# Re-homing the staging tile for the per-layer embedding input, and the resulting rotation of weight staging tiles over two pools in the MLP phase

A Trainium2 kernel in Tile, reviewed for correctness before it was run.

## The reference

~~~python
import math
import jax
import jax.numpy as jnp
from jax import lax
import numpy as np
D_MODEL = 1024
BATCH = 1
SEQ = 512
DEPTH = 1
HG_HEADS = 8
HG_DK = 128
HG_DV = 128
HG_WIDTH = HG_HEADS * HG_DK
HG_VWIDTH = HG_HEADS * HG_DV
HG_CHUNK = 64
NSA_HEADS = 16
NSA_KV = 4
NSA_GROUP = NSA_HEADS // NSA_KV
NSA_DH = 64
NSA_WIDTH = NSA_HEADS * NSA_DH
NSA_KVW = NSA_KV * NSA_DH
CMP_LEN = 32
CMP_STRIDE = 16
CMP_HIDDEN = 256
SEL_BLOCK = 64
SEL_TOPK = 16
WINDOW = 512
Q_BLOCK = 64
ROPE_THETA = 500000.0
ROPE_DIM = NSA_DH // 4
D_FF = 4 * D_MODEL
PLE_DIM = 256
EPS = 1e-6
NEG = -1e30
IN_SIZES = [HG_WIDTH, HG_WIDTH, HG_VWIDTH, HG_VWIDTH,
            NSA_WIDTH, 6 * NSA_KVW, 3 * NSA_HEADS,
            D_MODEL, D_MODEL]
N_IN = int(sum(IN_SIZES))
SPLIT_POINTS = [int(v) for v in np.cumsum(IN_SIZES)[:-1]]
kernel_name = "hybrid_hgrn2_nsa_sandwich_block"
def rms_norm(x, w):
    xf = x.astype(jnp.float32)
    y = xf * lax.rsqrt(jnp.mean(xf * xf, axis=-1, keepdims=True) + EPS)
    return y.astype(x.dtype) * w
def masked_softmax(s, mask):
    s = jnp.where(mask, s.astype(jnp.float32), NEG)
    pr = jax.nn.softmax(s, axis=-1)
    return jnp.where(mask, pr, 0.0)
def rope_tables(T):
    half = ROPE_DIM // 2
    inv = jnp.asarray(ROPE_THETA ** (-np.arange(half) * 2.0 / ROPE_DIM), jnp.float32)
    ang = jnp.arange(T, dtype=jnp.float32)[:, None] * inv[None, :]
    return jnp.cos(ang), jnp.sin(ang)
def apply_partial_rope(x, cos, sin):
    half = ROPE_DIM // 2
    extra = x.ndim - 3
    shp = (cos.shape[0],) + (1,) * extra + (half,)
    c = cos.reshape(shp).astype(x.dtype)
    s = sin.reshape(shp).astype(x.dtype)
    x1 = x[..., :half]
    x2 = x[..., half:ROPE_DIM]
    rest = x[..., ROPE_DIM:]
    return jnp.concatenate([x1 * c - x2 * s, x2 * c + x1 * s, rest], axis=-1)
def hgrn2_mixer(q, f_pre, i_in, g, lb, gnorm_w):
    B, T, _ = q.shape
    n = T // HG_CHUNK
    f32 = jnp.float32
    qf = jax.nn.silu(q.astype(f32)) * (HG_DK ** -0.5)
    forget = lb + (1.0 - lb) * jax.nn.sigmoid(f_pre.astype(f32))
    k = 1.0 - forget
    logf = jnp.log(forget)
    def heads(t, d):
        return t.reshape(B, n, HG_CHUNK, HG_HEADS, d).transpose(1, 0, 3, 2, 4)
    qc, kc, lc = heads(qf, HG_DK), heads(k, HG_DK), heads(logf, HG_DK)
    vc = heads(i_in.astype(f32), HG_DV)
    causal = jnp.tril(jnp.ones((HG_CHUNK, HG_CHUNK), dtype=bool))
    def step(S, inp):
        qj, kj, vj, lj = inp
        b = jnp.cumsum(lj, axis=2)
        o_inter = jnp.einsum('bhtk,bhkv->bhtv', qj * jnp.exp(b), S)
        rel = b[:, :, :, None, :] - b[:, :, None, :, :]
        decay = jnp.exp(jnp.where(causal[:, :, None], rel, -jnp.inf))
        A = jnp.einsum('bhtk,bhsk,bhtsk->bhts', qj, kj, decay)
        o = o_inter + jnp.einsum('bhts,bhsv->bhtv', A, vj)
        b_last = b[:, :, -1:, :]
        S = jnp.exp(b_last[:, :, 0, :, None]) * S + jnp.einsum(
            'bhsk,bhsv->bhkv', kj * jnp.exp(b_last - b), vj)
        return S, o
    S0 = jnp.zeros((B, HG_HEADS, HG_DK, HG_DV), f32)
    _, o = lax.scan(step, S0, (qc, kc, vc, lc))
    o = o.transpose(1, 0, 3, 2, 4).reshape(B, T, HG_HEADS, HG_DV)
    gh = g.astype(f32).reshape(B, T, HG_HEADS, HG_DV)
    o = rms_norm(o, gnorm_w.astype(f32)) * jax.nn.silu(gh)
    return o.reshape(B, T, HG_VWIDTH).astype(q.dtype)
def nsa_mixer(q, kc, vc, ks, vs, kw, vw, gates, pe_k, pe_v, wk1, wk2, wv1, wv2):
    B, T, _ = q.shape
    G, R, Dh = NSA_KV, NSA_GROUP, NSA_DH
    scale = Dh ** -0.5
    cos, sin = rope_tables(T)
    q = q.reshape(B, T, G, R, Dh) * scale
    q_rot = apply_partial_rope(q, cos, sin)
    kvh = lambda t: t.reshape(B, T, G, Dh)
    ks = apply_partial_rope(kvh(ks), cos, sin)
    kw = apply_partial_rope(kvh(kw), cos, sin)
    n_cmp = (T - CMP_LEN) // CMP_STRIDE + 1
    blk_idx = np.arange(n_cmp)[:, None] * CMP_STRIDE + np.arange(CMP_LEN)[None, :]
    cmp_end = blk_idx[:, -1]
    def compress(t, pe, w1, w2):
        blocks = kvh(t)[:, blk_idx] + pe[:, None, :]
        flat = blocks.transpose(0, 1, 3, 2, 4).reshape(B, n_cmp, G, CMP_LEN * Dh)
        out = jax.nn.gelu(flat @ w1) @ w2
        return out.transpose(0, 2, 1, 3)
    k_cmp = compress(kc, pe_k, wk1, wk2)
    v_cmp = compress(vc, pe_v, wv1, wv2)
    n_sel = T // SEL_BLOCK
    top = min(SEL_TOPK, n_sel)
    sel_start = np.arange(n_sel) * SEL_BLOCK
    overlap = jnp.asarray(((blk_idx[:, :1] < sel_start[None, :] + SEL_BLOCK)
                           & (cmp_end[:, None] >= sel_start[None, :])).astype(np.float32))
    ks_blocks = ks.transpose(0, 2, 1, 3).reshape(B, G, n_sel, SEL_BLOCK * Dh)
    vs_blocks = kvh(vs).transpose(0, 2, 1, 3).reshape(B, G, n_sel, SEL_BLOCK * Dh)
    sel_ids = jnp.arange(n_sel)
    pad = ((0, 0), (0, 0), (WINDOW, 0), (0, 0))
    kw_pad = jnp.pad(kw.transpose(0, 2, 1, 3), pad)
    vw_pad = jnp.pad(kvh(vw).transpose(0, 2, 1, 3), pad)
    q_all = q.transpose(0, 2, 3, 1, 4)
    qr_all = q_rot.transpose(0, 2, 3, 1, 4)
    def block(c):
        s0 = c * Q_BLOCK
        t_pos = s0 + jnp.arange(Q_BLOCK)
        qb = lax.dynamic_slice_in_dim(q_all, s0, Q_BLOCK, axis=3)
        qr = lax.dynamic_slice_in_dim(qr_all, s0, Q_BLOCK, axis=3)
        s = jnp.einsum('bgrqd,bgnd->bgrqn', qb, k_cmp)
        p_cmp = masked_softmax(s, cmp_end[None, :] <= t_pos[:, None])
        o_cmp = jnp.einsum('bgrqn,bgnd->bgrqd', p_cmp, v_cmp)
        imp = jnp.einsum('bgrqn,ns->bgqs', p_cmp, overlap)
        cur = t_pos // SEL_BLOCK
        forced = ((sel_ids[None, :] == 0) | (sel_ids[None, :] == cur[:, None])
                  | (sel_ids[None, :] == cur[:, None] - 1))
        causal_blk = sel_ids[None, :] * SEL_BLOCK <= t_pos[:, None]
        imp = jnp.where(forced, jnp.inf, imp)
        imp = jnp.where(causal_blk, imp, -jnp.inf)
        _, idx = lax.top_k(imp, top)
        flat_idx = idx.reshape(B, G, Q_BLOCK * top, 1)
        kg = jnp.take_along_axis(ks_blocks, flat_idx, axis=2).reshape(
            B, G, Q_BLOCK, top * SEL_BLOCK, Dh)
        vg = jnp.take_along_axis(vs_blocks, flat_idx, axis=2).reshape(
            B, G, Q_BLOCK, top * SEL_BLOCK, Dh)
        key_pos = (idx[..., None] * SEL_BLOCK + jnp.arange(SEL_BLOCK)).reshape(
            B, G, Q_BLOCK, top * SEL_BLOCK)
        m_sel = (key_pos <= t_pos[None, None, :, None])[:, :, None]
        s = jnp.einsum('bgrqd,bgqkd->bgrqk', qr, kg)
        o_sel = jnp.einsum('bgrqk,bgqkd->bgrqd', masked_softmax(s, m_sel), vg)
        kwb = lax.dynamic_slice_in_dim(kw_pad, s0, WINDOW + Q_BLOCK, axis=2)
        vwb = lax.dynamic_slice_in_dim(vw_pad, s0, WINDOW + Q_BLOCK, axis=2)
        wpos = s0 - WINDOW + jnp.arange(WINDOW + Q_BLOCK)
        diff = t_pos[:, None] - wpos[None, :]
        m_win = (diff >= 0) & (diff < WINDOW) & (wpos[None, :] >= 0)
        s = jnp.einsum('bgrqd,bgkd->bgrqk', qr, kwb)
        o_win = jnp.einsum('bgrqk,bgkd->bgrqd', masked_softmax(s, m_win), vwb)
        return o_cmp, o_sel, o_win
    o_cmp, o_sel, o_win = lax.map(block, jnp.arange(T // Q_BLOCK))
    to_bthd = lambda o: o.transpose(1, 0, 4, 2, 3, 5).reshape(B, T, NSA_HEADS, Dh)
    gt = jax.nn.sigmoid(gates.astype(jnp.float32)).reshape(B, T, 3, NSA_HEADS, 1)
    out = (gt[:, :, 0] * to_bthd(o_cmp) + gt[:, :, 1] * to_bthd(o_sel)
           + gt[:, :, 2] * to_bthd(o_win))
    return out.reshape(B, T, NSA_WIDTH).astype(q.dtype)
def setup_inputs(seed: int = 0) -> dict:
    key = jax.random.key(seed)
    k = jax.random.split(key, 24)
    f32 = jnp.float32
    nrm = lambda kk, shape, sc: jax.random.normal(kk, shape, f32) * sc
    gain = lambda kk, n: 1.0 + 0.05 * jax.random.normal(kk, (DEPTH, n), f32)
    return {
        "x": nrm(k[0], (BATCH, SEQ, D_MODEL), 1.0),
        "p": nrm(k[1], (DEPTH, BATCH, SEQ, PLE_DIM), 1.0),
        "w_in": nrm(k[2], (DEPTH, D_MODEL, N_IN), D_MODEL ** -0.5),
        "w_branch_a": nrm(k[3], (DEPTH, HG_VWIDTH, D_MODEL), HG_VWIDTH ** -0.5),
        "w_branch_b": nrm(k[4], (DEPTH, NSA_WIDTH, D_MODEL), NSA_WIDTH ** -0.5),
        "w_out": nrm(k[5], (DEPTH, D_MODEL, D_MODEL), D_MODEL ** -0.5),
        "norm_pre_mix": gain(k[6], D_MODEL),
        "norm_post_mix": gain(k[7], D_MODEL),
        "norm_pre_mlp": gain(k[8], D_MODEL),
        "norm_post_mlp": gain(k[9], D_MODEL),
        "hg_lb_logits": nrm(k[10], (DEPTH + 1, HG_WIDTH), 0.5),
        "hg_gnorm": gain(k[11], HG_DV),
        "cmp_pe_k": nrm(k[12], (DEPTH, CMP_LEN, NSA_DH), 0.1),
        "cmp_pe_v": nrm(k[13], (DEPTH, CMP_LEN, NSA_DH), 0.1),
        "cmp_wk1": nrm(k[14], (DEPTH, CMP_LEN * NSA_DH, CMP_HIDDEN), (CMP_LEN * NSA_DH) ** -0.5),
        "cmp_wk2": nrm(k[15], (DEPTH, CMP_HIDDEN, NSA_DH), CMP_HIDDEN ** -0.5),
        "cmp_wv1": nrm(k[16], (DEPTH, CMP_LEN * NSA_DH, CMP_HIDDEN), (CMP_LEN * NSA_DH) ** -0.5),
        "cmp_wv2": nrm(k[17], (DEPTH, CMP_HIDDEN, NSA_DH), CMP_HIDDEN ** -0.5),
        "w_up": nrm(k[18], (DEPTH, D_MODEL, D_FF), D_MODEL ** -0.5),
        "w_down": nrm(k[19], (DEPTH, D_FF, D_MODEL), D_FF ** -0.5),
        "w_ple": nrm(k[20], (DEPTH, PLE_DIM, D_MODEL), PLE_DIM ** -0.5),
        "w_ple_gate": nrm(k[21], (DEPTH, D_MODEL, D_MODEL), D_MODEL ** -0.5),
        "norm_ple": gain(k[22], D_MODEL),
    }
def reference(x, p, w_in, w_branch_a, w_branch_b, w_out, norm_pre_mix, norm_post_mix,
              norm_pre_mlp, norm_post_mlp, hg_lb_logits, hg_gnorm, cmp_pe_k, cmp_pe_v,
              cmp_wk1, cmp_wk2, cmp_wv1, cmp_wv2, w_up, w_down, w_ple, w_ple_gate,
              norm_ple):
    lower_bounds = jnp.cumsum(jax.nn.softmax(hg_lb_logits.astype(jnp.float32), axis=0), axis=0)
    h = x
    for i in range(DEPTH):
        u = rms_norm(h, norm_pre_mix[i])
        proj = u @ w_in[i]
        hq, hf, hi, hg, nq, nkv, ngate, ga, gb = jnp.split(proj, SPLIT_POINTS, axis=-1)
        kc, vc, ks, vs, kw, vw = jnp.split(nkv, 6, axis=-1)
        y_a = hgrn2_mixer(hq, hf, hi, hg, lower_bounds[i], hg_gnorm[i])
        y_b = nsa_mixer(nq, kc, vc, ks, vs, kw, vw, ngate, cmp_pe_k[i], cmp_pe_v[i],
                        cmp_wk1[i], cmp_wk2[i], cmp_wv1[i], cmp_wv2[i])
        merged = (jax.nn.sigmoid(ga) * (y_a @ w_branch_a[i])
                  + jax.nn.sigmoid(gb) * (y_b @ w_branch_b[i]))
        h = h + rms_norm(merged @ w_out[i], norm_post_mix[i])
        v = rms_norm(h, norm_pre_mlp[i])
        ff = jnp.square(jax.nn.relu(v @ w_up[i])) @ w_down[i]
        h = h + rms_norm(ff, norm_post_mlp[i])
        e = (p[i] @ w_ple[i]) * jax.nn.sigmoid(h @ w_ple_gate[i])
        h = h + rms_norm(e, norm_ple[i])
    return h
_drawn_inputs = setup_inputs
def setup_inputs(seed=0):
    import zlib
    import numpy as np
    out = dict(_drawn_inputs(seed))
    spreads = {}
    factors = {'cmp_pe_k': 8.0}
    for name, (base, spread) in spreads.items():
        noise = np.random.default_rng([zlib.crc32(name.encode()), seed]).standard_normal(out[name].shape)
        drawn = base * np.exp(spread * noise) if base else spread * noise
        out[name] = jnp.asarray(drawn.astype(out[name].dtype))
    for name, factor in factors.items():
        out[name] = (out[name] * factor).astype(out[name].dtype)
    return out
~~~

## The kernel before

This version deadlocked:

~~~text
DeadlockException: Deadlock detected!
Tile raw_10047 (needed by I-10048, InstTensorTensor from kernel.py::940) is waiting for a slot of tag 'raw' (without tag= or offset=, a tile's tag is its name) of pool 'wts' (bufs=2); all of that tag's slots are held by raw_10005, raw_9648.
If the tiles on a line above must be live at the same time, raise bufs= for their tag or give some of them another tag.
  line 1074, in kernel: with _tile.TileContext(nc, schedule_with_timeline_sim=True) as tc:
~~~

Parts that the change does not touch are left out, as marked.

~~~python
from contextlib import ExitStack
import concourse.bass as bass
import concourse.tile as tile
from concourse import mybir
from concourse._compat import with_exitstack
FT = mybir.dt.float32
FR = mybir.dt.float32r
BF = mybir.dt.bfloat16
U8 = mybir.dt.uint8
AF = mybir.ActivationFunctionType
OP = mybir.AluOpType
AX = mybir.AxisListType
PSUM = bass.MemoryType.PSUM
DRAM = bass.MemoryType.DRAM
T = 512
D = 1024
NT = 4
NK = 8
EPS = 1e-6
HG = 8
C_KC, C_VC, C_KS, C_VS, C_KW, C_VW = (5120 + 256 * i for i in range(6))
C_NQ, C_GATE, C_GA, C_GB = 4096, 6656, 6704, 7728
@with_exitstack
def hybrid_layer(ctx: ExitStack, tc: tile.TileContext, x, p, w_in, w_branch_a, w_branch_b, w_out,
# ... lines 25 to 34 left out
    const = ctx.enter_context(tc.tile_pool(name="const", bufs=1))
    wpool = [tc.alloc_tile_pool(name="wts", bufs=3, side="right")]
    scr = ctx.enter_context(tc.tile_pool(name="scr", bufs=1, space=DRAM))
# ... lines 38 to 41 left out
    ident = const.tile([128, 128], FT, name="ident")
    identr = const.tile([128, 128], FR, name="identr")
    identb = const.tile([128, 128], BF, name="identb")
    half = const.tile([128, 4], FT, name="half")
# ... lines 46 to 52 left out
    def spread(scale=1.0):
        n = len(rec)
        for i, ins in enumerate(rec):
            pos = i / n * scale * marks[-1][1] if marks else 0
            after = next((a for a, w in marks if w >= pos), None)
            if after is not None and i:
                tc.add_manual_dep(ins, after.name, mybir.DependencyInfo(
# ... lines 60 to 69 left out
    RAWS, PAIRS = (2, 4), (3, 3)
# ... lines 71 to 74 left out
    def raw_tile():
        i, pl = w_pool("raw")
        return pl.tile([128, 1024], FT, name="raw", tag="raw", bufs=RAWS[i])
    def pair_of(src, a, b):
        i, pl = w_pool("pair")
        hi, lo = (pl.tile([128, 1024], FR, name=n, tag=n, bufs=PAIRS[i])[:, :a * b].rearrange(
# ... lines 81 to 83 left out
    def weights(parts, shape):
        a, b = shape
        raw = raw_tile()[:, :a * b].rearrange("p (a b) -> p a b", a=a)
        for src, (p0, p1), (a0, a1), (c0, c1) in parts:
            sp.dma_start(raw[p0:p1, a0:a1, c0:c1], src)
# ... lines 89 to 91 left out
    def job_t(w, c0, mov, psp, m=128):
        hi, lo = w_simple(w, 0, NK, c0, m)
        ps = psp.tile([128, 512], FT, name="ps", tag="main")
# ... lines 95 to 97 left out
    def job_n(chunks, stat, psp, evac):
        for t in range(NT):
            ps = psp.tile([128, 512], FT, name="ps", tag="main")
# ... lines 101 to 120 left out
    def rstd(dst, ss, eps, pool_):
        m = pool_.tile(list(ss.shape), FT, name="ms", tag="ms")
        dve.tensor_scalar(m, ss, 1.0 / D, eps, op0=OP.mult, op1=OP.add)
        pool.tensor_tensor(dst, m, half[:, :ss.shape[1]], op=OP.pow)
    def transpose4(psp, srcs, tag="tr"):
        ps = psp.tile([128, 512], FT, name="tr", tag=tag)
# ... lines 127 to 129 left out
    ut_pool = tc.alloc_tile_pool(name="ut", reuse_waits="tile", bufs=1)
    uh = ut_pool.tile([128, NK, 512], FR, name="uh")
    ul = ut_pool.tile([128, NK, 512], FR, name="ul")
    mainp = tc.alloc_tile_pool(name="mainp", reuse_waits="tile", bufs=2, space=PSUM)
    with tc.tile_pool(name="pre", reuse_waits="tile", bufs=2) as pre, \
            tc.tile_pool(name="prep", reuse_waits="tile", bufs=2, space=PSUM) as prep:
        xs = [pre.tile([128, D], FT, name="xt", bufs=4) for _ in range(NT)]
        wrow = pre.tile([1, D], FT, name="wrow", bufs=1)
        ones = pre.tile([1, 128], FT, name="ones", bufs=1)
# ... lines 139 to 147 left out
        wps = prep.tile([128, D], FT, name="wps", bufs=1)
# ... lines 149 to 151 left out
        for t in range(NT):
            sq = pre.tile([128, D], FT, name="sq")
            ss = pre.tile([128, 1], FT, name="ss")
            rs = pre.tile([128, 1], FT, name="rs")
            act.activation(sq, xs[t], AF.Square, accum_out=ss)
            rstd(rs, ss, EPS, pre)
            un = pre.tile([128, D], FT, name="un")
# ... lines 159 to 164 left out
    gA_d = scr.tile([8, 128, 512], FT, name="gA_d")
    gB_d = scr.tile([8, 128, 512], FT, name="gB_d")
    yh_d = scr.tile([128, 8, 512], FT, name="yh_d")
    yl_d = scr.tile([128, 8, 512], FT, name="yl_d")
    def gate_tanh(c0, dst, pl, m0, m1):
        for m in range(m0, m1):
            pb = job_t(w_in, c0 + m * 128, (uh, ul), mainp)
            tg = pl.tile([128, 512], FT, name="gt", tag="gt")
            act.activation(tg, pb, AF.Tanh, scale=0.5)
            act.dma_start(dst[m], tg)
    ns_keep = tc.alloc_tile_pool(name="nsk", reuse_waits="tile", bufs=1, side="right")
    bd = ns_keep.tile([128, 4, 64], FT, name="bd")
    pool.memset(bd, 0.0)
    vch = ns_keep.tile([128, 4, 128], FR, name="vch")
    gate = ns_keep.tile([128, NT, 48], FT, name="gate")
    cmask = ns_keep.tile([128, NT, 32], FT, name="cmask")
    sp.dma_start(cmask, c_cmask.rearrange("(t p) n -> p t n", p=128))
    valid = ns_keep.tile([128, NT], FT, name="valid")
    dve.memset(valid, 1.0)
    dve.tensor_scalar(valid[:, 0:1], cmask[:, 0, 0:1], 0.0, None, op0=OP.is_equal)
    rope = ns_keep.tile([128, NT, 32], FT, name="rope")
    sp.dma_start(rope, c_rope.rearrange("(t p) n -> p t n", p=128))
    causal = ns_keep.tile([128, 128], BF, name="causal")
    cf = ns_keep.tile([128, 128], FT, name="cf")
    sp.dma_start(cf, c_causal)
    dve.tensor_copy(causal, cf)
    hgc = tc.alloc_tile_pool(name="hgc", bufs=1)
    cp = tc.alloc_tile_pool(name="cp", reuse_waits="tile", bufs=1)
    prp = tc.alloc_tile_pool(name="prp", reuse_waits="tile", bufs=2, space=PSUM)
    def main_ps():
        return mainp.tile([128, 512], FT, name="ps", tag="main")
    def cmp_ps():
        return prp.tile([128, 512], FT, name="cps", tag="cp")
    pets = []
    for b in range(2):
        pet = cp.tile([128, 16], FT, name=f"pet{b}")
        pen = cp.tile([16, 128], FT, name="pen")
# ... lines 202 to 206 left out
    def cmp_load(b):
        kcd = [cp.tile([128, 512], FT, name=f"kcd{g}", bufs=2) for g in range(4)]
# ... lines 209 to 215 left out
    def cmp_core(b, kcd):
        pet = pets[b]
        ph = cmp_ps()
        for a in range(2):
            xh = cp.tile([128, 8, 4, 32], FR, name="xh", bufs=2)
            xl = cp.tile([128, 8, 4, 32], FR, name="xl", bufs=2)
            for g in range(4):
                xf = cp.tile([128, 8, 32], FT, name="xf", bufs=2)
# ... lines 224 to 228 left out
            for c in range(2):
                hi, lo = w_simple(cmp_w1[b], (2 * a + c) * 512, 4, 0, 256)
                for k in range(4):
                    J = 4 * c + k
# ... lines 233 to 236 left out
    def cmp_out(b, ph):
        hx = cp.tile([128, 256], FT, name="hx")
        act.copy(hx, ph[:, :256])
        ht = cp.tile([128, 256], FT, name="ht")
# ... lines 241 to 248 left out
        hT = cp.tile([128, 2, 128], FT, name="hT")
        act.copy(hT, pt[:, :256].rearrange("p (a b) -> p a b", a=2))
        w2 = cp.tile([128, 2, 128], FT, name="w2")
# ... lines 252 to 262 left out
        else:
# ... lines 264 to 267 left out
            vc = cp.tile([32, 4, 64], FT, name="vc")
# ... lines 269 to 272 left out
    ns = tc.alloc_tile_pool(name="ns", reuse_waits="tile", bufs=2, side="right")
    def rope_apply(xn, t, H):
# ... lines 275 to 277 left out
        a = ns.tile([128, H, 16], FT, name="ra", tag=f"ra{H}")
        b = ns.tile([128, H, 16], FT, name="rb", tag=f"rb{H}")
# ... lines 280 to 285 left out
    def tr_r(srcs):
        ps = trp[0].tile([128, 512], FR, name="trr", tag=trp[1])
# ... lines 288 to 291 left out
    def kv_job(pr, ck, cv, kdst, vdst, chunks=None):
        KH, KL, V = [], [], vdst
        st = ns.tile([128, 2, NT, 2, 128], FR, name="stage", bufs=1)
        hn, ln = st[:, 0], st[:, 1]
        def evac(t, ps):
            kn = ns.tile([128, 2, 64], FT, name="knat")
# ... lines 298 to 321 left out
    def q_main(g):
        qsn = ns.tile([128, NT, 4, 128], FR, name="stage", bufs=1)
        qn = ns.tile([128, NT, 256], FT, name="qn", bufs=1)
# ... lines 325 to 340 left out
    def q_rest(qsn, qn):
        qs = [ns.tile([128, 512], FR, name="qs", tag="qs", bufs=8) for _ in range(4)]
# ... lines 343 to 349 left out
        for i in range(2):
            ps = trp[0].tile([128, 512], FT, name="trq", tag=trp[1])
# ... lines 352 to 354 left out
            qq = ns.tile([128, 512], FT, name="qt", bufs=2)
# ... lines 356 to 358 left out
    def cmp_soft(g, qt):
        pc = trp[0].tile([128, 512], FT, name="pc", tag=trp[1])
# ... lines 361 to 365 left out
        sc = ns.tile([128, NT, 4, 32], FT, name="sc")
# ... lines 367 to 369 left out
        mx = ns.tile([128, 16], FT, name="cmx")
# ... lines 371 to 373 left out
        sm = ns.tile([128, 16], FT, name="csm")
        dve.tensor_reduce(sm, s3, axis=AX.X, op=OP.add)
        rc = ns.tile([128, 16], FT, name="crc")
# ... lines 377 to 381 left out
    def cmp_probs(sc):
        chl = []
        for t in range(NT):
            pct = trp[0].tile([128, 512], FT, name="pct", tag=trp[1])
# ... lines 386 to 388 left out
            if t % 2 == 0:
                chl.append(ns.tile([128, 512], FR, name="chl", bufs=4))
# ... lines 391 to 394 left out
    def attend(g, qs, chl, kvs):
        P2, j = divmod(g, 2)
        def scores(t, br):
            KH, KL, V = kvs[br]
            q, nk = slice(t * 128, t * 128 + 128), (t + 1) * 128
            Ps, sums = [], at.tile([128, 4], FT, name="sums", bufs=4)
            for h in range(4):
                ps = nsp.tile([128, 512], FT, name="ps_s", tag="sc")
# ... lines 403 to 405 left out
                nm = at.tile([128, 1], FT, name="nm", bufs=6)
                dve.tensor_reduce(nm, ps[:, :nk], axis=AX.X, op=OP.max, negate=True)
                pt = at.tile([128, 512], FT, name="P", bufs=8)
                act.activation(pt[:, :nk], ps[:, :nk], AF.Exp, bias=nm, accum_out=sums[:, h:h + 1])
                Ps.append(pt)
            r = at.tile([128, 4], FT, name="r", bufs=4)
# ... lines 412 to 420 left out
        def values(t, br, Ps, py):
            V = kvs[br][2]
            for kt in range(t + 1):
                ps = transpose4(nsp, [Ps[h][:, kt * 128:kt * 128 + 128] for h in range(4)])
                hi = at.tile([128, 512], FR, name="pth")
                lo = at.tile([128, 512], FR, name="ptl")
# ... lines 427 to 429 left out
        def store(t, py):
            q = slice(t * 128, t * 128 + 128)
            a, b = slice(j * 64, j * 64 + 64), slice(64 - j * 64, 128 - j * 64)
            tmp = at.tile([128, 512], FT, name="ytmp", bufs=1)
            act.activation(tmp[a], py[b], AF.Copy, scale=0.5)
            dve.scalar_tensor_tensor(tmp[a], py[a], 0.5, tmp[a], op0=OP.mult, op1=OP.add)
            yh = at.tile([128, 512], FR, name="yh", bufs=1)
            yl = at.tile([128, 512], FR, name="yl", bufs=1)
# ... lines 438 to 445 left out
        for i, (t, br) in enumerate(steps):
            nxt = scores(*steps[i + 1]) if i + 1 < len(steps) else None
            if br == 0:
                py = nsp.tile([128, 512], FT, name="py", tag="py")
# ... lines 450 to 460 left out
    def ks_tiles():
        return [[ns.tile([128, 512], FR, name="kt", bufs=8) for _ in range(4)] for _ in range(2)]
    def kv_tiles(pl):
        return ([[pl.tile([128, 512], FR, name="kt", bufs=8) for _ in range(4)] for _ in range(2)],
                [[pl.tile([128, 4, 128], FR, name="V", bufs=4) for _ in range(2)] for _ in range(2)])
# ... lines 466 to 468 left out
    gp = tc.alloc_tile_pool(name="gp", reuse_waits="tile", bufs=2)
    k0 = kv(0, 0, first_chunks)
    kcd = cmp_load(0)
    lbl = cp.tile([16, 128], FT, name="lbl")
# ... lines 473 to 475 left out
    lbt = cp.tile([128, 16], FT, name="lbt")
    dve.tensor_copy(lbt, lbp[:, :16])
    lbd = cp.tile([128, 8], FT, name="lbd")
    dve.tensor_sub(lbd, lbt[:, 0:8], lbt[:, 8:16])
    act.activation(lbd, lbd, AF.Tanh, scale=0.5)
    lba = hgc.tile([128, 8], FT, name="lba")
    lbb = hgc.tile([128, 8], FT, name="lbb")
    lbn = hgc.tile([128, 8], FT, name="lbn")
# ... lines 484 to 486 left out
    masks = hgc.tile([128, 576], U8, name="masks")
    maskf = cp.tile([128, 576], FT, name="maskf")
    sp.dma_start(maskf, c_masks)
    dve.tensor_copy(masks, maskf)
    gnr = hgc.tile([128, 128], FT, name="gnr")
# ... lines 492 to 508 left out
    kv2 = tc.alloc_tile_pool(name="kv2", reuse_waits="tile", bufs=1)
    kv_dst.append(kv_tiles(kv2))
    trp[:] = [mainp, "main"]
    nsp = tc.alloc_tile_pool(name="nsp", reuse_waits="tile", bufs=2, space=PSUM)
    at = gp = tc.alloc_tile_pool(name="at", reuse_waits="tile", bufs=2, side="right")
# ... lines 514 to 572 left out
    yb_hi = tc.alloc_tile_pool(name="ybh", reuse_waits="tile", bufs=1, side="right")
    ybh = yb_hi.tile([128, 8, 512], FR, name="ybh", tag="yh")
    yt_pool = tc.alloc_tile_pool(name="yt", reuse_waits="tile", bufs=1, side="right")
    yah = yt_pool.tile([128, 8, 512], FR, name="yah")
    yal = yt_pool.tile([128, 8, 512], FR, name="yal")
    hg = tc.alloc_tile_pool(name="hg", reuse_waits="tile", bufs=2)
    hgp = tc.alloc_tile_pool(name="hgp", reuse_waits="tile", bufs=2, space=PSUM)
    ATs = []
    for i in range(2):
        at = hg.tile([128, 4, 128], FT, name=f"at{i}", bufs=1)
# ... lines 583 to 586 left out
    def hgrn_main(pr):
        v = hg.tile([128, NT, 256], FT, name="v")
        job_n(n_chunks(w_in, [(2048 + pr * 256, 256)]), (uh, ul), mainp,
              lambda t, ps: act.copy(v[:, t], ps))
        g2 = hg.tile([128, NT, 256], FT, name="g2")
        def evac_g(t, ps):
            tg = hg.tile([128, 256], FT, name="tg")
# ... lines 594 to 600 left out
        for j in range(2):
            h = 2 * pr + j
            pf = job_t(w_in, 1024 + h * 128, (uh, ul), mainp)
            th = hg.tile([128, 512], FT, name="th")
            act.activation(th, pf, AF.Tanh, scale=0.5)
            f = hg.tile([128, 512], FT, name="f", bufs=4)
            dve.tensor_scalar(f, th, lba[:, h:h + 1], lbb[:, h:h + 1], op0=OP.mult, op1=OP.add)
            ks = hg.tile([128, 512], FT, name="ks", bufs=4)
            dve.tensor_scalar(ks, th, lbn[:, h:h + 1], lba[:, h:h + 1], op0=OP.mult, op1=OP.add)
            pq = job_t(w_in, h * 128, (uh, ul), mainp)
            tq = hg.tile([128, 512], FT, name="tq")
            act.activation(tq, pq, AF.Tanh, scale=0.5)
            qa = hg.tile([128, 4, 192], FT, name="qa", bufs=4)
# ... lines 614 to 616 left out
            qp = hg.tile([128, 512], FT, name="qp", bufs=4)
# ... lines 618 to 622 left out
    def hgrn_head(h, f, ks, qa, qp, v, g2):
        j = h % 2
        at = ATs[j]
        def products(mov):
            ps = hgp.tile([128, 4, 256], FT, name="lev", tag="lev", bufs=2)
# ... lines 628 to 639 left out
                dve.copy_predicated(at, masks[:, None, 0:128].to_broadcast([128, 4, 128]),
                                    ps[:, :, 0:128])
                place(1, masks[:, 128:192], ps[:, :, 128:192])
            elif b < 32:
                o = 192 if b == 2 else 384
                for i, w in enumerate((b, 2 * b, 2 * b)):
                    place(w, masks[:, o + 64 * i:o + 64 * i + 64], ps[:, :, 64 * i:64 * i + 64])
            else:
                for s0 in (0, 64):
                    act.copy(at[s0:s0 + 32, :, s0 + 32:s0 + 64], ps[s0:s0 + 32, :, s0 // 2:s0 // 2 + 32])
                act.copy(at[32:64, :, 64:128], ps[32:64, :, 64:128])
                act.copy(at[0:32, :, 64:128], ps[0:32, :, 128:192])
        prev = 1, products(qa)
        tv = f.rearrange("p (n two) -> p n two", two=2)
        qv, kf = qp.rearrange("p (n two) -> p n two", two=2), ks.rearrange("p (n two) -> p n two", two=2)
        dve.tensor_mul(qv[:, :, 1], qv[:, :, 1], tv[:, :, 0])
        dve.tensor_mul(kf[:, :, 0], kf[:, :, 0], tv[:, :, 1])
        tot = hg.tile([128, 256], FT, name="tot1")
        dve.tensor_mul(tot, tv[:, :, 0], tv[:, :, 1])
        yield True
        for b in (2, 8, 32):
            n = 128 // b
            mov = hg.tile([128, 4, 192], FT, name="mov", bufs=3)
            t4 = tot.rearrange("p (n four) -> p n four", four=4)
            tc4 = tot.rearrange("p (c n four) -> p c n four", c=4, four=4)
            act.copy(mov[:, :, 0:64].rearrange("p c (n b) -> p c n b", b=b), second(qp, b))
            qv = qp.rearrange("p (n two b) -> p n two b", two=2, b=b)[:, :, 1, :]
            tv = tot.rearrange("p (n two) -> p n two", two=2)
            dve.tensor_mul(qv, qv, tv[:, :, 0:1].to_broadcast([128, 2 * n, b]))
            qh = second(qp, 2 * b)
            m2, m3 = (mov[:, :, o:o + 64].rearrange("p c (n b) -> p c n b", b=2 * b) for o in (64, 128))
            act.copy(m2, qh)
            shape = [128, 4, n // 4, 2 * b]
            dve.tensor_mul(m3, qh, tc4[:, :, :, 1:2].to_broadcast(shape))
            dve.tensor_mul(qh, m3, tc4[:, :, :, 0:1].to_broadcast(shape))
            ps = products(mov)
            sf = hg.tile([128, n, 3], FT, name=f"sf{b}")
            act.copy(sf[:, :, 2], t4[:, :, 3])
            dve.tensor_mul(sf[:, :, 1], t4[:, :, 2], t4[:, :, 3])
            dve.tensor_mul(sf[:, :, 0], t4[:, :, 1], sf[:, :, 1])
            nt = hg.tile([128, n], FT, name=f"tot{b}")
            dve.tensor_mul(nt, t4[:, :, 0], sf[:, :, 0])
            kq = ks.rearrange("p (n four b) -> p n four b", four=4, b=b)[:, :, 0:3, :]
            dve.tensor_mul(kq, kq, sf[:, :, :, None].to_broadcast([128, n, 3, b]))
            tot = nt
            place_all(*prev)
            prev = b, ps
            yield True
        place_all(*prev)
        pk = hgp.tile([128, 512], FT, name="pk", tag="misc")
        for c in range(3):
            pe.transpose(pk[:, c * 128:c * 128 + 128], ks[:, c * 128:c * 128 + 128], ident)
        yield True
        kn = hg.tile([128, 384], FT, name="kn", bufs=1)
        act.copy(kn, pk[:, :384])
        vj = v[:, :, j * 128:(j + 1) * 128]
        pu = hgp.tile([128, 512], FT, name="pu", tag="misc")
        for c in range(3):
            m = pe.matmul(pu[:, c * 128:c * 128 + 128], kn[:, c * 128:c * 128 + 128], vj[:, c],
                          start=True, stop=True)
        mark(m, 1.5)
        yield True
        S = hg.tile([128, 3, 128], FT, name="S")
        act.copy(S[:, 0], pu[:, 0:128])
        for c in range(1, 3):
            dve.scalar_tensor_tensor(S[:, c], S[:, c - 1], tot[:, c:c + 1],
                                     pu[:, c * 128:c * 128 + 128], op0=OP.mult, op1=OP.add)
        po = hgp.tile([128, 512], FT, name="po", tag="misc")
        for c in range(4):
            s = slice(c * 128, c * 128 + 128)
            m = pe.matmul(po[:, s], at[:, c], vj[:, c], start=True, stop=(c == 0))
            if c:
                m = pe.matmul(po[:, s], qp[:, s], S[:, c - 1], start=False, stop=True)
        mark(m, 1.5)
        yield True
        sq = hg.tile([128, 512], FT, name="hsq", bufs=1)
        act.activation(sq, po, AF.Square)
        ss = hg.tile([128, 4], FT, name="ss")
        dve.tensor_reduce(ss, sq.rearrange("p (c d) -> p c d", c=4), axis=AX.X, op=OP.add)
        ms = hg.tile([128, 4], FT, name="hms")
        dve.tensor_scalar(ms, ss, 1.0 / 128, EPS * 512.0, op0=OP.mult, op1=OP.add)
        rs = hg.tile([128, 4], FT, name="hrs")
        pool.tensor_tensor(rs, ms, half, op=OP.pow)
        yield True
        y = hg.tile([128, 4, 128], FT, name="y", bufs=1)
        for c in range(4):
            dve.scalar_tensor_tensor(y[:, c], po[:, c * 128:c * 128 + 128], rs[:, c:c + 1],
                                     g2[:, c, j * 128:j * 128 + 128], op0=OP.mult, op1=OP.mult)
        yield True
        py = transpose4(hgp, [y[:, c] for c in range(4)], tag="misc")
        split(yah[:, h], yal[:, h], py)
    for pr in range(4):
        heads, v, g2 = hgrn_main(pr)
        rec.clear()
        marks.clear()
        if pr == 1:
            for k in range(8):
                sp.dma_start(ybh[:, k].bitcast(FT), yh_d[:, k])
        live = [hgrn_head(2 * pr + j, *heads[j], v, g2) for j in range(2)]
        while live:
            live = [g for g in live if next(g, None) is not None]
    gate_tanh(C_GA, gA_d, hg, 3, 8)
    spread(1)
    hgp.release()
    hg.release()
    hgc.release()
    ut_pool.release()
    hpool = tc.alloc_tile_pool(name="hp", reuse_waits="tile", bufs=1)
    facc = hpool.tile([128, NT, D], FT, name="facc")
    h1_d = scr.tile([NT, 128, D], FT, name="h1_d")
    pw_d = scr.tile([NT, 128, D], FT, name="pw_d")
    wty = tc.alloc_tile_pool(name="wty", reuse_waits="tile", bufs=3)
    mg = tc.alloc_tile_pool(name="mg", reuse_waits="tile", bufs=1)
    mgh = mg.tile([128, 8, 512], FR, name="mgh")
    mgl = mg.tile([128, 8, 512], FR, name="mgl")
    yb_pool = tc.alloc_tile_pool(name="yb", reuse_waits="tile", bufs=1)
    ybl = yb_pool.tile([128, 8, 512], FR, name="ybl", tag="yl")
    wb = w_branch_b.rearrange("(a j k p) c -> j p a k c", a=2, j=2, p=64)
    def weights_b(m):
        return weights([(wb[j, :, a, :, m * 128:(m + 1) * 128], (j * 64, j * 64 + 64),
                         (4 * a, 4 * a + 4), (0, 128)) for j in range(2) for a in range(2)], (8, 128))
    with tc.tile_pool(name="mm", reuse_waits="tile", bufs=2, side="right") as mm:
        def weights_a(m):
            return w_simple(w_branch_a, 0, NK, m * 128, 128)
        steps = [(0, m) for m in range(2)]
        for m in range(8):
            steps += [(1, m)] + ([(0, m + 2)] if m + 2 < 8 else [])
        ahead = [weights_a(m) for m in range(2)]
        ahead.append(weights_b(0))
        wpool.append(wty)
        turn["raw"], turn["pair"] = [0, 1, 1], [0, 1]
        for k in range(8):
            sp.dma_start(ybl[:, k].bitcast(FT), yl_d[:, k])
        gated = {}
        for br, m in steps:
            g = mm.tile([128, 512], FT, name="tab"[:1] + "ab"[br], bufs=4 if br == 0 else 2)
            pool.dma_start(g, (gA_d, gB_d)[br][m])
            w = ahead.pop(0) if ahead else (weights_a, weights_b)[br](m)
            ps = mainp.tile([128, 512], FT, name="ps", tag="main")
            y = ((yah, yal), (ybh, ybl))[br]
            for k in range(NK):
                mm3(ps, w[0][:, k], w[1][:, k], y[0][:, k], y[1][:, k], k == 0, k == NK - 1)
            dve.scalar_tensor_tensor(g, g, 1.0, ps, op0=OP.add, op1=OP.mult)
            gated[br, m] = g
            if br:
                a = gated[0, m]
                dve.tensor_add(a, a, g)
                split(mgh[:, m], mgl[:, m], a)
    mainp.release()
    yt_pool.release()
    yb_hi.release()
    yb_pool.release()
    tp = ctx.enter_context(tc.tile_pool(name="tp", reuse_waits="tile", bufs=2, space=PSUM))
    af = tc.alloc_tile_pool(name="af", reuse_waits="tile", bufs=1, side="right")
    A11, A12, A22, S1, S2, S3, S4 = (
        tuple(af.tile([128, 4, 256], FR, name=f"{n}{e}") for e in "hl")
        for n in ("a11", "a12", "a22", "s1", "s2", "s3", "s4"))
    def row(pool_, w, name, r=None):
        r = pool_.tile([128, D], FT, name=name, bufs=1) if r is None else r
        pool.dma_start(r, row_bcast(w, D))
        return r
    def to_t(src, t, hi, lo):
        for g in range(2):
            ps = transpose4(tp, [src[:, (4 * g + i) * 128:(4 * g + i + 1) * 128] for i in range(4)])
            s = (slice(None), slice(4 * g, 4 * g + 4), slice(t * 128, t * 128 + 128))
            split(hi[s], lo[s], ps.rearrange("p (k t) -> p k t", k=4))
    def proj_n(w, stat, nk, evac):
        for c in range(2):
            ch = [w_simple(w, kk * 128, 2, c * 512, 512) for kk in range(0, nk, 2)]
            for t in range(NT):
                ps = tp.tile([128, 512], FT, name="acc", tag="acc", bufs=3)
                s = slice(t * 128, t * 128 + 128)
                for k in range(nk):
                    hi, lo = ch[k // 2]
                    pe.matmul(ps, stat[0][:, k, s], hi[:, k % 2], start=(k == 0), stop=False)
                    pe.matmul(ps, stat[0][:, k, s], lo[:, k % 2], start=False, stop=False)
                    pe.matmul(ps, stat[1][:, k, s], hi[:, k % 2], start=False, stop=(k == nk - 1))
                evac(c, t, ps)
    def halves(ap):
        return [ap[:, 0:512], ap[:, 512:1024]]
    def sumsq(pl, src, dst):
        sq = pl.tile([128, 512], FT, name="sqs", bufs=1)
        act.activation(sq, src, AF.Square, accum_out=dst)
    def rms(pl, ss, eps):
        a = pl.tile([128, 1], FT, name="rsa")
        b = pl.tile([128, 1], FT, name="rsb")
        r = pl.tile([128, 1], FT, name="rsr")
        dve.tensor_scalar(a, ss[:, 0:1], 1.0 / D, eps, op0=OP.mult, op1=OP.add)
        dve.scalar_tensor_tensor(b, ss[:, 1:2], 1.0 / D, a, op0=OP.mult, op1=OP.add)
        pool.tensor_tensor(r, b, half[:, 0:1], op=OP.pow)
        return r
    def residual(pl, zws, ss, eps, base, dst):
        r = rms(pl, ss, eps)
        for z, b, d in zip(zws, halves(base), halves(dst)):
            dve.scalar_tensor_tensor(d, z, r, b, op0=OP.mult, op1=OP.add)
    with tc.tile_pool(name="wo", reuse_waits="tile", bufs=2, side="right") as wo:
        pn = raw_tile().rearrange("p (t c) -> p t c", t=NT)
        sp.dma_start(pn, p.rearrange("(t q) c -> q t c", q=128))
        pth = wo.tile([128, 2, 512], FR, name="pth", bufs=1)
        ptl = wo.tile([128, 2, 512], FR, name="ptl", bufs=1)
        for i in range(2):
            ps = transpose4(tp, [pn[:, t, i * 128:(i + 1) * 128] for t in range(NT)])
            split(pth[:, i], ptl[:, i], ps)
        w_post = row(wo, norm_post_mix, "w_post")
        w_pre = row(wo, norm_pre_mlp, "w_pre")
        sss = [wo.tile([128, 2], FT, name="ssz", bufs=4) for _ in range(NT)]
        def evac_o(c, t, ps):
            sumsq(wo, ps, sss[t][:, c:c + 1])
            zw = halves(facc[:, t])[c]
            dve.tensor_mul(zw, ps, halves(w_post)[c])
            if c == 0:
                return
            xt = wo.tile([128, D], FT, name="xt")
            pool.dma_start(xt, x[t * 128:(t + 1) * 128])
            residual(wo, halves(facc[:, t]), sss[t], 4 * EPS, xt, xt)
            s2 = wo.tile([128, 2], FT, name="ssh")
            for i, hh in enumerate(halves(xt)):
                sumsq(wo, hh, s2[:, i:i + 1])
            r = rms(wo, s2, EPS)
            vn = facc[:, t]
            for hh, w, d in zip(halves(xt), halves(w_pre), halves(vn)):
                dve.scalar_tensor_tensor(d, hh, r, w, op0=OP.mult, op1=OP.mult)
            sp.dma_start(h1_d[t], xt)
            to_forms(vn, t)
        def to_forms(vn, t):
            s = (slice(None), slice(None), slice(t % 2 * 128, t % 2 * 128 + 128))
            def into(form, src):
                split(form[0][s], form[1][s], src)
            ps = [transpose4(tp, [vn[:, (4 * g + i) * 128:(4 * g + i + 1) * 128] for i in range(4)])
                  .rearrange("p (k t) -> p k t", k=4) for g in range(2)]
            f0, f1 = (facc[:, t, g * 512:g * 512 + 512].rearrange("p (k t) -> p k t", k=4)
                      for g in range(2))
            if t < 2:
                for form, q, f in ((A11, ps[0], f0), (A12, ps[1], f1)):
                    into(form, q)
                    act.copy(f, q)
                return
            g0, g1 = (facc[:, t - 2, g * 512:g * 512 + 512].rearrange("p (k t) -> p k t", k=4)
                      for g in range(2))
            act.copy(f0, ps[0])
            dve.tensor_add(f1, f0, ps[1])
            into(A22, ps[1])
            dve.tensor_sub(f0, g0, f0)
            dve.tensor_sub(g0, f1, g0)
            into(S2, g0)
            into(S3, f0)
            into(S1, f1)
            dve.tensor_sub(g1, g1, g0)
            into(S4, g1)
        proj_n(w_out, (mgh, mgl), NK, evac_o)
        def evac_p(c, t, ps):
            e = wo.tile([128, 512], FT, name="pe")
            act.copy(e, ps)
            sp.dma_start(pw_d[t, :, c * 512:c * 512 + 512], e)
        proj_n(w_ple, (pth, ptl), 2, evac_p)
    mg.release()
    ff = tc.alloc_tile_pool(name="ff", reuse_waits="tile", bufs=2)
    w_post2 = row(ff, norm_post_mlp, "w_post2")
    ssf = [ff.tile([128, 2], FT, name=f"ssf{t}", bufs=1) for t in range(NT)]
    fbuf = {}
    def product(ps, wt, form, first, last=False):
        for c in range(2):
            for k in range(4):
                f, e = first and c == 0 and k == 0, last and k == 3
                cs = slice(c * 128, c * 128 + 128)
                for n, (l, r) in enumerate(((wt[0], form[0]), (wt[0], form[1]), (wt[1], form[0]))):
                    pe.matmul(ps[:, c], l[:, k, cs], r[:, k], start=f and n == 0,
                              stop=e and n == 2, skip_group_check=True)
    def finish(src, g, ch, th):
        r = ff.tile([128, 2, 256], FT, name="r")
        act.activation(r, src, AF.Relu)
        act.activation(r, r, AF.Square)
        d = (slice(None), slice(2 * ch, 2 * ch + 2), slice(256 * th, 256 * th + 256))
        split(fbuf[g][0][d], fbuf[g][1][d], r)
    def up_group(g):
        fbuf[g] = [ff.tile([128, 4, 512], FR, name=f"f{e}") for e in "hl"]
        def block(i, j):
            raw = raw_tile().rearrange("p (a b) -> p a b", a=4)
            sp.dma_start(raw, k_rows(w_up, i * 512, 4, g * 512 + j * 256, 256))
            return raw
        def bank(tag, bufs):
            return tp.tile([128, 512], FT, name=tag, tag=tag, bufs=bufs).rearrange(
                "p (c t) -> p c t", c=2)
        def side(src):
            d = ff.tile([128, 2, 256], FT, name="side", bufs=4)
            act.copy(d, src)
            return d
        b11 = block(0, 0)
        X = bank("up", 3)
        product(X, pair_of(b11, 4, 256), A11, True)
        m1 = side(X)
        yield
        b21 = block(1, 0)
        Z = bank("tr", 2)
        product(Z, pair_of(b21, 4, 256), A12, True, True)
        dve.tensor_add(m1, m1, Z)
        finish(m1, g, 0, 0)
        b12, b22 = block(0, 1), block(1, 1)
        dve.tensor_sub(b11, b12, b11)
        t2 = raw_tile().rearrange("p (a b) -> p a b", a=4)
        dve.tensor_sub(t2, b22, b11)
        product(X, pair_of(t2, 4, 256), S2, False)
        u2 = side(X)
        dve.tensor_sub(b12, b22, b12)
        Y = bank("up", 3)
        product(Y, pair_of(b12, 4, 256), S3, True)
        product(X, pair_of(b11, 4, 256), S1, False)
        w = side(X)
        dve.tensor_add(w, w, Y)
        finish(w, g, 1, 1)
        yield
        product(X, pair_of(b22, 4, 256), S4, False, True)
        finish(X, g, 1, 0)
        dve.tensor_sub(b21, b21, t2)
        product(Y, pair_of(b21, 4, 256), A22, False, True)
        dve.tensor_add(u2, u2, Y)
        finish(u2, g, 0, 1)
        yield
    groups = [up_group(g) for g in range(8)]
    steps = [(0, 1)]
    for g in range(8):
        steps += [(g, 2)] + ([(g + 1, 1)] if g < 7 else []) + [(g, 3)]
    done = {}
    def up_to(g):
        while done.get(g) != 3:
            i, n = steps.pop(0)
            next(groups[i])
            done[i] = n
    def down(qd, evac):
        w = w_down[qd * 1024:(qd + 1) * 1024]
        for c in range(2):
            ch = [w_simple(w, kk * 128, 2, c * 512, 512) for kk in range(0, NK, 2)]
            for t in range(NT):
                ps = tp.tile([128, 512], FT, name="acc", tag="acc", bufs=3)
                s = slice(t * 128, t * 128 + 128)
                for k in range(NK):
                    hi, lo = ch[k // 2]
                    fh, fl = fbuf[2 * qd + k // 4]
                    pe.matmul(ps, fh[:, k % 4, s], hi[:, k % 2], start=(k == 0), stop=False)
                    pe.matmul(ps, fh[:, k % 4, s], lo[:, k % 2], start=False, stop=False)
                    pe.matmul(ps, fl[:, k % 4, s], hi[:, k % 2], start=False, stop=(k == NK - 1))
                evac(c, t, ps)
    for qd in range(3):
        up_to(2 * qd + 1)
        def evac_d(c, t, ps, qd=qd):
            d = facc[:, t, c * 512:c * 512 + 512]
            if qd == 0:
                act.copy(d, ps)
            else:
                dve.tensor_add(d, ps, d)
        down(qd, evac_d)
    up_to(7)
    af.release()
    endp = tc.alloc_tile_pool(name="endp", reuse_waits="tile", bufs=1, side="right")
    vh2 = endp.tile([128, NK, 512], FR, name="vh2")
    vl2 = endp.tile([128, NK, 512], FR, name="vl2")
    pw = endp.tile([128, NT, D], FT, name="pw")
    w_pl = row(endp, norm_ple, "w_pl")
    def evac_d3(c, t, ps):
        d = facc[:, t, c * 512:c * 512 + 512]
        dve.tensor_add(d, ps, d)
        sumsq(ff, d, ssf[t][:, c:c + 1])
        dve.tensor_mul(d, d, halves(w_post2)[c])
        if c == 1:
            h1 = endp.tile([128, D], FT, name="h1", bufs=2)
            sp.dma_start(h1, h1_d[t])
            residual(ff, halves(facc[:, t]), ssf[t], EPS, h1, facc[:, t])
            to_t(facc[:, t], t, vh2, vl2)
    for t in range(NT):
        sp.dma_start(pw[:, t], pw_d[t])
    sse = [ff.tile([128, 2], FT, name="sse", bufs=4) for _ in range(NT)]
    down(3, evac_d3)
    rest = ff.tile([128, 4, 512], FT, name="rest", tag="fh")
    tgs = ff.tile([128, 4, 512], FT, name="tgs", tag="fl")
    def evac_e(c, t, ps):
        tg = tgs[:, t % 2]
        act.activation(tg, ps, AF.Tanh, scale=0.5)
        d = pw[:, t, c * 512:c * 512 + 512]
        dve.scalar_tensor_tensor(d, tg, 1.0, d, op0=OP.add, op1=OP.mult)
        sumsq(ff, d, sse[t][:, c:c + 1])
        z = rest[:, 2 * (t % 2) + c]
        if c == 0:
            z = d
        dve.tensor_mul(z, d, halves(w_pl)[c])
        if c == 1:
            r = rms(ff, sse[t], 4 * EPS)
            for i, zz in enumerate((pw[:, t, 0:512], z)):
                o = rest[:, 2 * (t % 2) + i]
                dve.scalar_tensor_tensor(o, zz, r, halves(facc[:, t])[i], op0=OP.mult, op1=OP.add)
                sp.dma_start(out[t * 128:(t + 1) * 128, i * 512:i * 512 + 512], o)
    proj_n(w_ple_gate, (vh2, vl2), NK, evac_e)
    endp.release()
    ff.release()
# ... lines 1033 to 1035 left out
_INS = ['x', 'p', 'w_in', 'w_branch_a', 'w_branch_b', 'w_out', 'norm_pre_mix', 'norm_post_mix',
# ... lines 1037 to 1060 left out
def kernel(**inputs):
# ... lines 1062 to 1068 left out
    for name, a in [(n, inputs[n]) for n in _INS] + list(_constants().items()):
        a = _np.ascontiguousarray(a)
        arrays[f"in_{name}_dram"] = a
        args.append(nc.dram_tensor(f"in_{name}_dram", a.shape, _mybir.dt.from_np(a.dtype), kind="ExternalInput").ap())
    args.append(nc.dram_tensor("out_0_dram", (1, T, D), _mybir.dt.float32, kind="ExternalOutput").ap())
# ... lines 1074 to 1078 left out
~~~

## The change

The previous version ran out of `raw` staging slots while the MLP's Winograd-style up projection was being scheduled. The change loads `p` into a tile of the `wo` pool under the existing tag `xt`, which has the same shape as the later `xt` tiles, so it no longer uses a `raw` tile. This costs no extra SBUF. It also moves every later `raw` tile one place along the `[0, 1, 1]` rotation between `wts` (2 slots) and `wty` (4 slots).

~~~diff
--- before.py
+++ after.py
@@ -832,9 +832,9 @@
         r = rms(pl, ss, eps)
         for z, b, d in zip(zws, halves(base), halves(dst)):
             dve.scalar_tensor_tensor(d, z, r, b, op0=OP.mult, op1=OP.add)
     with tc.tile_pool(name="wo", reuse_waits="tile", bufs=2, side="right") as wo:
-        pn = raw_tile().rearrange("p (t c) -> p t c", t=NT)
+        pn = wo.tile([128, D], FT, name="xt").rearrange("p (t c) -> p t c", t=NT)
         sp.dma_start(pn, p.rearrange("(t q) c -> q t c", q=128))
         pth = wo.tile([128, 2, 512], FR, name="pth", bufs=1)
         ptl = wo.tile([128, 2, 512], FR, name="ptl", bufs=1)
         for i in range(2):
~~~

## The check

The check is the build for the chip, then a run in the instruction-level simulator with its race detector on. The run must end, and the outputs must be finite and agree with the reference within bounds. The ways it can end:

A. it passes
B. a data race: two accesses to the same memory (SBUF, PSUM or DRAM) that nothing orders, a PSUM bank conflict among them
C. a semaphore race: a wait that different increments can meet, or an increment or clear that is not ordered with a wait and can change what the wait sees
D. deadlock or hang: instructions wait on each other for ever, whether the build finds the cycle, the simulator stops, or the run times out
E. NaN or inf turns up in an output or on the way
F. wrong values: finite, but they differ from the reference by more than the check allows
G. a read of memory that was never written or still holds another tile's data, or an access out of bounds
H. the build refuses the kernel: no space, an operand or instruction that the hardware rules do not allow, or a check of the builder such as low-precision accumulation
I. the chip stops the program with an error

## The review, before the run

**Where the old deadlock sat.** Line 940 is `dve.tensor_sub(t2, b22, b11)`. Counting one id per tile and per instruction gives 42 ids from `b21` to `t2`, which matches 10005 to 10047. It gives 357 ids from `b11` to `b21` across `(g-1, 3)` and a `down`, which matches 9648 to 10005. So `b11`, `b21` and `t2` of an even group (2, 4 or 6) all fell in `wts`, which has two slots. Neither holder can be freed before `t2` is written: `b11` is still to be paired for S1, and `b21 - t2` needs `t2` itself.

**Raw rotation, recounted.** Number the `raw` tiles from the reset of `turn`.
- The merge loop takes 13 (16 steps less 3 in `ahead`).
- The old `pn` is number 13, `w_out` takes 14..21, and `w_ple` takes 22 and 23.
- Group 0 takes 24..28, group 1 takes 29..33, and `b11` of group 2 is 34.
- `down(0)` takes 35..42, then `b21`, `b12`, `b22`, `t2` of group 2 are 43..46.

The numbers 34, 43 and 46 are all 1 mod 3. That agrees with the message and fixes the phase even though `w_pool` is not shown. A pair of groups plus a `down` takes 18 tiles, which is 0 mod 3, so the pattern repeats.

**After the change.** Everything after the merge loop moves by one, so `wts` now gets old numbers that are 2 mod 3.
- Even group: `b12` is in `wts`; `b11`, `b21`, `b22`, `t2` are in `wty`. That is four live tiles in four slots.
- Odd group: `b11`, `b22` are in `wts` (two of two); `b21`, `b12`, `t2` are in `wty`.
- The next even `b11` (in `wty`) is requested before `(g, 3)`. By then `b12` has been paired, so `b21`, `t2` and the new `b11` make three.
- The next odd `b11` (in `wts`) meets at most `b12`, which is freed by its own pairing in step 2.
- During `down`, `wty` holds one early `b11` and has three slots left, while `wts` is free. The final `down(3)` and `w_ple_gate` hold no early block.

The even group has no spare `wty` slot, so this is the place that deserves the least trust. Older tenants of those slots free themselves without needing the new tile.

**The `xt` tag.** `wo` has `bufs=2`, and `pn` and the four `xt` tiles have the same bytes. `pn` is released after its eight transposes, which need only `tr` banks and the splits to `pth`/`ptl`. `xt` for t=0 takes the second slot, and t=1 waits for `pn`. No `evac_o` result feeds those transposes, so there is no cycle. Tile orders the overwriting DMA after the PE reads. The view `[128, 4, 256]` is the same as before, and `sp.dma_start(pn, ...)` fills it whole.

**Other slots.**
- Pair turns are unchanged because `pn` never used a pair. `down` holds four pairs, two in each pool of three.
- `fh`/`fl` have two slots. `fbuf[2]` is created before `down(0)` but first written in `(2, 2)`, after `down(0)`.
- `up` has three banks: X and Y of one group plus X of the next. With `tr` 2 and `acc` 3 that makes eight banks.
- `side` has four buffers and at most three live tiles.

**PSUM accumulation.** `start` is set only at c=0, k=0, n=0. As the Trainium skill's PSUM page states, that clears the written bits of the whole bank, so the c=1 columns overwrite first and then accumulate. The mid-group reads by `side(X)` are ordered by Tile before the next product into X.

**Algebra.** X goes P1, +P6, +P5, +P3, and Y is P7 − P4.
- C11 = P1 + P2.
- C22 = U4 + P7.
- C12 = U4 + P3.
- C21 = U2 + P7 − P4.

`to_forms` yields S1 = A21 + A22, S2 = S1 − A11, S3 = A11 − A21 and S4 = A12 − S2. The `finish` indices match the quadrants.

**Space and build rules.** No tag grows, and the `wo` footprint is the same. Hi/lo splitting keeps the numerics close to fp32.

The remaining doubt is the code left out and the tail, which the earlier deadlock kept from running.

A 0.87, B 0.01, C 0.01, D 0.05, E 0.01, F 0.03, G 0.01, H 0.01, I 0.00

Forecast: A

## The result

The version passed the check. It also gave the right result on a Trainium2 chip.

## Why

**What the earlier try decides.** The deadlock message names line 940, `dve.tensor_sub(t2, b22, b11)`, and the tile created just before it, raw_10047, which is `t2`. Its two holders can be counted.

- Counting 24 matmuls per `product` and two instructions per split gives 42 ids from `b21` to `t2`, so raw_10005 is `b21`.
- From `b11` to `b21`, across the previous group's third part and one `down`, the count is 357. So raw_9648 is `b11` of an even group, 2, 4 or 6.

In code order the tiles are `b11`, `b21`, `t2`. The waiter is the last of them. Line 940 itself reads `b11`, and `dve.tensor_sub(b21, b21, t2)` reads `t2`. Both holders therefore needed the tile that waited for them.

**What the change does.** `pn` was not a holder. Moving it frees no slot at the stuck point. It takes one step out of the `[0, 1, 1]` rotation, so each later `raw` tile takes its predecessor's place.

With numbering from the reset, group 2's `b11`, `b21` and `t2` were 34, 43 and 46, all 1 mod 3, and the message puts that class in `wts`. After the change `wts` gets the old numbers that are 2 mod 3.

- Even group: `b12` (44) is in `wts`. `b11`, `b21`, `b22` (45) and `t2` are in `wty`, four live tiles in the four slots of `RAWS, PAIRS = (2, 4), (3, 3)`.
- Odd group: `b11` (47) and `b22` (50) are in `wts`, two of two. `b21`, `b12` and `t2` (48, 49, 51) are in `wty`. The next `b11` (52) is the fourth there at most.

Two groups and a `down` take 18 tiles, a multiple of three, so the pattern repeats.

**Small slips, not run.** With three `wty` slots, `t2` would wait behind `b11`, `b22` and `b21`. Line 940 reads the first two and the third needs `t2`, so the deadlock would return. Removing two more `raw` tiles between the reset of `turn` and the groups would bring back the old phase.

**The `xt` slots.** `pn = wo.tile([128, D], FT, name="xt")` shares two slots with the four later `xt` tiles. Its last readers are the eight transposes before `proj_n(w_out, ...)`, which need nothing from `evac_o`. The `xt` of t=1 takes its slot after them. The tag and its size already existed, so no space is added.

**PSUM and numbers.** X is read by `side(X)` between products and then accumulated further. Tile orders each read before the next product. Only the first matmul of a bank has `start`. By the Trainium skill's page "PSUM — Partial Sum Buffer", that clears the bits of the whole bank, so the c=1 columns overwrite and then add. A second `start` at c=1 would clear the bits of the c=0 half, and the next product would overwrite its partial sum there (not run).

The four results match the Winograd form: P1+P2, P1+P6+P5+P7, P1+P6+P5+P3, and P1+P6+P7−P4, the minus coming from `b21 - t2`.

**Not settled.** The body of `w_pool` is left out; a period-three rotation is inferred from the list and fits the message. No slot log of the passing build is shown, so the new placement is counted, not observed.

## On a chip

The skill's page "PSUM — Partial Sum Buffer" says that the written bits on a chip persist from earlier kernels and that wrong accumulation there raises no error, so a simulator pass alone does not prove the `start` flags on hardware. Here the version also gave the right result on a Trainium2 chip; that report covers the result only, and nothing shown speaks of timing or of repeated runs.

## The review in hindsight

The forecast was right. The deciding step was "Everything after the merge loop moves by one, so `wts` now gets old numbers that are 2 mod 3", together with the count of live tiles per pool for even and odd groups. Fixing the phase from the message's ids, rather than from the unseen `w_pool`, made that step sound.

One reason was loose. For the old deadlock the review said "`b11` is still to be paired for S1". The shorter and stronger reason is that `dve.tensor_sub(t2, b22, b11)` reads `b11`, so `b11` cannot be released before the very instruction that waits. The conclusion is the same.

The review named the even group's full `wty` as the least trusted place. By count it has no spare slot: four live tiles in four slots. The odd group's `wts`, with `b11` and `b22` in two slots, has none either.

## What to carry to other kernels

When tiles of one tag rotate over several pools, adding or removing one tile moves every later tile one place along the rotation, and so puts some of them in another pool. Recount the live tiles per pool over a whole period, not only at the line that deadlocked. Tile and instruction ids in a deadlock message can be counted against the code to name the holders and fix the phase. A tile that is not among the holders can still be the cure, through the shift alone.
